# A change to a kernel

A Trainium2 kernel in raw Bass. Each change is traced through the code before it is run; then its result is given, and at the end why.

## The inputs

From the reference program:

~~~python
D_MODEL = 1024
BATCH = 1
SEQ = 512
DEPTH = 1
CHUNK = 64
PLE_DIM = 256
SG_BLOCK = 128
SG_GROUPS = 4
SG_WIDTH = 512
SG_GROUP_CH = SG_WIDTH // SG_GROUPS
SB_HEADS = 8
SB_HEAD_DIM = 64
SB_WIDTH = SB_HEADS * SB_HEAD_DIM
SB_QBLOCK = 128
IN_SIZES = (SG_WIDTH, SG_WIDTH, SB_WIDTH, SB_WIDTH, SB_WIDTH, D_MODEL, D_MODEL)
IN_PROJ_WIDTH = 2 * SG_WIDTH + 3 * SB_WIDTH + 2 * D_MODEL
IN_SPLITS = (SG_WIDTH, 2 * SG_WIDTH, 2 * SG_WIDTH + SB_WIDTH, 2 * SG_WIDTH + 2 * SB_WIDTH,
             2 * SG_WIDTH + 3 * SB_WIDTH, 2 * SG_WIDTH + 3 * SB_WIDTH + D_MODEL)
N_EXPERTS = 64
N_GROUPS = 8
TOPK_GROUPS = 4
TOP_K = 8
EXPERT_FF = 256
SHARED_FF = 256
ROUTED_SCALE = 2.5
MOE_BLOCK = 128
LN_EPS = 1e-5
DEEPNORM_ALPHA = (2.0 * DEPTH) ** 0.25
DEEPNORM_BETA = (8.0 * DEPTH) ** -0.25
kernel_name = "hybrid_sgmlp_stickbreak_moe_deepnorm"
_drawn_inputs = setup_inputs
def setup_inputs(seed: int = 0) -> dict:
    key = jax.random.key(seed)
    ks = jax.random.split(key, 26)
    L = DEPTH
    D = D_MODEL
    def nrm(k, shape, scale):
        return jax.random.normal(k, shape, jnp.float32) * scale
    return {
        "x": nrm(ks[0], (BATCH, SEQ, D), 1.0),
        "p": nrm(ks[1], (DEPTH, BATCH, SEQ, PLE_DIM), 1.0),
        "ln_in_g": 1.0 + nrm(ks[2], (D,), 0.02),
        "ln_in_b": nrm(ks[3], (D,), 0.02),
        "w_in": nrm(ks[4], (L, D, IN_PROJ_WIDTH), D ** -0.5),
        "sg_ln_g": 1.0 + nrm(ks[5], (L, SG_WIDTH), 0.02),
        "sg_ln_b": nrm(ks[6], (L, SG_WIDTH), 0.02),
        "sg_w_s": nrm(ks[7], (L, SG_GROUPS, SG_BLOCK, SG_BLOCK), SG_BLOCK ** -0.5),
        "sg_b_s": 1.0 + nrm(ks[8], (L, SG_GROUPS, SG_BLOCK), 0.1),
        "w_branch_a": nrm(ks[9], (L, SG_WIDTH, D), SG_WIDTH ** -0.5),
        "w_branch_b": nrm(ks[10], (L, SB_WIDTH, D), SB_WIDTH ** -0.5),
        "w_out": nrm(ks[11], (L, D, D), D ** -0.5 * DEEPNORM_BETA),
        "ln1_g": 1.0 + nrm(ks[12], (L, D), 0.02),
        "ln1_b": nrm(ks[13], (L, D), 0.02),
        "router_w": nrm(ks[14], (L, D, N_EXPERTS), D ** -0.5),
        "router_bias": nrm(ks[15], (L, N_EXPERTS), 0.01),
        "moe_w_gate": nrm(ks[16], (L, N_EXPERTS, D, EXPERT_FF), D ** -0.5),
        "moe_w_up": nrm(ks[17], (L, N_EXPERTS, D, EXPERT_FF), D ** -0.5),
        "moe_w_down": nrm(ks[18], (L, N_EXPERTS, EXPERT_FF, D), EXPERT_FF ** -0.5 * DEEPNORM_BETA),
        "sh_w_gate": nrm(ks[19], (L, D, SHARED_FF), D ** -0.5),
        "sh_w_up": nrm(ks[20], (L, D, SHARED_FF), D ** -0.5),
        "sh_w_down": nrm(ks[21], (L, SHARED_FF, D), SHARED_FF ** -0.5 * DEEPNORM_BETA),
        "ple_w_proj": nrm(ks[22], (L, PLE_DIM, D), PLE_DIM ** -0.5 * DEEPNORM_BETA),
        "ple_w_gate": nrm(ks[23], (L, D, D), D ** -0.5),
        "ln2_g": 1.0 + nrm(ks[24], (L, D), 0.02),
        "ln2_b": nrm(ks[25], (L, D), 0.02),
    }
def setup_inputs(seed=0):
    import zlib
    import numpy as np
    out = dict(_drawn_inputs(seed))
    spreads = {}
    factors = {'sg_ln_g': 3.49, 'sg_ln_b': 3.434, 'ln2_g': 2.854, 'ln2_b': 2.807}
    for name, (base, spread) in spreads.items():
        noise = np.random.default_rng([zlib.crc32(name.encode()), seed]).standard_normal(out[name].shape)
        drawn = base * np.exp(spread * noise) if base else spread * noise
        out[name] = __import__('jax').numpy.asarray(drawn.astype(out[name].dtype))
    for name, factor in factors.items():
        out[name] = (out[name] * factor).astype(out[name].dtype)
    return out
~~~

## The kernel

This version passes the check below. Parts that the changes do not touch are left out, as marked.

~~~python
from contextlib import ExitStack
from dataclasses import dataclass
import concourse.bass as bass
from concourse import mybir
P = 128
D = 1024
SEQ = 512
NT = SEQ // P
KD = D // P
SG = 512
SGG = 4
HEADS = 8
# ... lines 13 to 165 left out
class NormSemaphores:
    def __init__(self, nc, ctx):
        def sem(name):
            return ctx.enter_context(nc.semaphore(f"norm_{name}"))
# ... lines 170 to 173 left out
        self.scaled, self.gained, self.normed, self.turned = sem("scaled"), sem("gained"), sem("normed"), sem("turned")
# ... lines 175 to 177 left out
class RowNorm:
    SPREAD = 5
    def __init__(self, nc, m, ps, s, banks=(0,)):
        self.nc, self.m, self.ps, self.s, self.banks = nc, m, ps, s, banks
        self.before = s.norms * NT
        self.affine_count = 16 * (s.norms + 1)
        s.norms += 1
    def load_gain(self, sp, gain):
        sp.dma_start(self.m.ln_g[:], gain.partition_broadcast(P)).then_inc(self.s.gain_in, 16)
# ... lines 187 to 196 left out
    def keep_shift(self, act):
        act.wait_ge(self.s.normed, self.before + 1)
        self.nc.scalar.activation(self.m.ln_b[:], self.spread_view(), ACT.Copy).then_inc(self.s.shift_in, 16)
    def load_affine(self, sp, gain, bias):
        sp.dma_start(self.m.ln_g[:], gain.partition_broadcast(P)).then_inc(self.s.gain_in, 16)
        sp.dma_start(self.m.ln_b[:], bias.partition_broadcast(P)).then_inc(self.s.shift_in, 16)
    def store(self, sp, t, rows):
        sp.wait_ge(self.s.normed, self.before + t + 1)
        sp.dma_start(rows[t * P:(t + 1) * P, :], self.m.x[:, t]).then_inc(self.s.rows_out, 16)
    def stored(self, sp):
        sp.wait_ge(self.s.rows_out, 16 * (self.before + NT))
# ... lines 208 to 220 left out
    def deviate(self, act, t):
        act.wait_ge(self.s.moments, self.before + t + 1)
        deviation(self.nc, self.m, t).then_inc(self.s.rooted, 1)
    def finish(self, dve, t):
        dve.wait_ge(self.s.rooted, self.before + t + 1)
        scale_and_shift(self.nc, self.m, lambda ins: self.chained(dve, ins), t).then_inc(self.s.stats_done, 1)
    def centre(self, act, t):
        m = self.m
        act.wait_ge(self.s.stats_done, self.before + t + 1)
        self.nc.scalar.activation(m.x[:, t], m.x[:, t], ACT.Identity, bias=m.nmr[:, t],
                                  scale=m.rstd[:, t]).then_inc(self.s.scaled, 1)
    def gain(self, dve, t):
        m = self.m
        if t == 0:
            dve.wait_ge(self.s.gain_in, self.affine_count)
        dve.wait_ge(self.s.scaled, self.before + t + 1)
        self.nc.vector.tensor_tensor(m.x[:, t], m.x[:, t], m.ln_g[:], ALU.mult).then_inc(self.s.gained, 1)
    def shift(self, pool, t):
        m = self.m
        if t == 0:
            pool.wait_ge(self.s.shift_in, self.affine_count)
        pool.wait_ge(self.s.gained, self.before + t + 1)
        self.nc.gpsimd.tensor_tensor(m.x[:, t], m.x[:, t], m.ln_b[:], ALU.add).then_inc(self.s.normed, 1)
    def finish_on_vector(self, dve, t, spread=False):
        nc, m, s, count = self.nc, self.m, self.s, self.before + t + 1
        shift = self.spread_view() if spread else m.ln_b[:]
        dve.wait_ge(s.gain_in, self.affine_count)
        dve.wait_ge(s.moments, count)
        nc.vector.scalar_tensor_tensor(out=m.x[:, t], in0=m.x[:, t], scalar=m.mv[:, t, 0:1], in1=m.ln_g[:],
                                       op0=ALU.subtract, op1=ALU.mult).then_inc(s.scaled, 1)
        dve.wait_ge(s.rooted, count)
        nc.vector.reciprocal(m.rstd[:, t], m.rstd[:, t]).then_inc(s.stats_done, 1)
        dve.wait_ge(s.scaled, count)
        dve.wait_ge(s.stats_done, count)
        if t:
            dve.wait_ge(s.normed, count - 1)
        if spread:
            dve.wait_ge(s.spread, 1)
        else:
            dve.wait_ge(s.shift_in, self.affine_count)
        dve.sem_inc(s.gained, 1)
        nc.vector.scalar_tensor_tensor(out=m.x[:, t], in0=m.x[:, t], scalar=m.rstd[:, t], in1=shift,
                                       op0=ALU.mult, op1=ALU.add).then_inc(s.normed, 1)
# ... lines 264 to 266 left out
    def turn(self, pe, t):
        b = self.banks[t % len(self.banks)]
        pe.wait_ge(self.s.normed, self.before + t + 1)
        if t >= len(self.banks):
            pe.wait_ge(self.s.lo_done, self.before + t + 1 - len(self.banks))
# ... lines 272 to 275 left out
    def high_part(self, act, t):
        act.wait_ge(self.s.turned, self.before + t + 1)
        self.nc.scalar.activation(self.m.act_hi[:, :, t * P:(t + 1) * P], self.view(t),
                                  ACT.Copy).then_inc(self.s.hi_done, 1)
    def low_part(self, dve, t):
        m = self.m
        dve.wait_ge(self.s.hi_done, self.before + t + 1)
# ... lines 283 to 374 left out
class FirstExperts:
    def __init__(self, nc, m, ctx, a, acc_odd_dram):
        def sem(name):
            return ctx.enter_context(nc.semaphore(f"moe_{name}"))
# ... lines 379 to 389 left out
    def clear(self, pool, q):
        self.nc.gpsimd.memset(self.m.xg[q][:], 0.0).then_inc(self.cleared, 1)
    def store_zeros(self, pool):
        pool.wait_ge(self.cleared, 1)
        for t in range(NT):
            self.nc.gpsimd.dma_start(self.acc_odd[t * P:(t + 1) * P, :], self.m.xg[0][:]).then_inc(self.put[1], 16)
class MergedTurn:
    BANKS = (3, 5)
    def __init__(self, nc, m, ps, ctx):
        self.nc, self.m, self.ps = nc, m, ps
        self.turned, self.hi_done, self.lo_done, self.rows_in = (
            ctx.enter_context(nc.semaphore(f"merged_{n}")) for n in ("turned", "hi_done", "lo_done", "rows_in"))
# ... lines 402 to 420 left out
def mix_stage(nc, m, ps, stack, norm_semaphores, a, h0, ring, merged_turn, CAP):
# ... lines 422 to 439 left out
    norm = RowNorm(nc, m, ps, norm_semaphores, banks=(3, 5))
# ... lines 441 to 456 left out
    def sync(sp):
        def load_rows(t):
            sp.dma_start(m.x[:, t], a["x"][0][t * P:(t + 1) * P, :]).then_inc(norm_semaphores.rows_in[t], 16)
# ... lines 460 to 486 left out
    def tensor(pe):
# ... lines 488 to 512 left out
        def first_unit(between):
            for i in range(2):
                w_hi, w_lo = ring.hi(i), ring.lo(i)
                rows = [(m.act_hi[:, 4 * i + k, 0:P], m.act_lo[:, 4 * i + k, 0:P]) for k in range(4)]
                if i == 0:
                    pe.wait_ge(norm_semaphores.hi_done, 1)
# ... lines 519 to 526 left out
                if i == 0:
                    pe.wait_ge(norm_semaphores.lo_done, 1)
# ... lines 529 to 559 left out
        for t, between in ((1, 2), (2, 3), (3, None)):
            pe.wait_ge(norm_semaphores.lo_done, t + 1)
# ... lines 562 to 782 left out
    def vector(dve):
# ... lines 784 to 788 left out
        def rows_statistics(t):
            dve.wait_ge(norm_semaphores.rows_in[t], 16)
            norm.statistics(dve, t)
        rows_statistics(0)
        norm.finish_on_vector(dve, 0, spread=True)
# ... lines 794 to 797 left out
        norm.finish_on_vector(dve, 1)
# ... lines 799 to 801 left out
        norm.finish_on_vector(dve, 2)
        rows_statistics(3)
        norm.low_part(dve, 2)
        norm.finish_on_vector(dve, 3)
# ... lines 806 to 892 left out
                    chained(nc.vector.tensor_tensor_scan(m.stick[:, b, 0:n][:, ::-1], m.sig_neg[:, b, 0:n][:, ::-1],
                                                         m.sig_neg[:, b, 0:n][:, ::-1], 1.0, ALU.mult, ALU.bypass))
                    nc.vector.tensor_tensor(m.sig_pos[s % 4][:, 0:n], m.sig_pos[s % 4][:, 0:n],
                                            m.stick[:, b, 1:n + 1], ALU.mult).then_inc(a_ready, 1)
            if p % 2 == 0 and p >= 2:
                merge(p // 2 - 1)
            for i in SPLIT_AFTER_PAIR.get(p, ()):
                ring.split_lo(dve, i)
        low_yb(NT - 1)
        for g in range(8, 16):
            merge(g)
            for i in SPLIT_AFTER_GATE.get(g, ()):
                ring.split_lo(dve, i)
            if g == 14:
                ring.split_lo(dve, 23)
                merged_turn.low_part(dve, 0)
        ring.split_lo(dve, 24)
        merged_turn.low_part(dve, 1)
    return Stage(sync, tensor, scalar, vector, gpsimd)
def out_stage(nc, m, ps, stack, norm_semaphores, a, h0, h1, ring, merged_turn, routing, early):
    MAIN = (7, 2)
    FIRST = DENSE_PIECES - 4
    def sem(name):
        return stack.enter_context(nc.semaphore(f"out_{name}"))
    summed, added = sem("summed"), sem("added")
    for half in range(2):
        ring.freed[FIRST + half], ring.freed[FIRST + 2 + half] = (summed, 2 * NT - 1), (summed, 2 * NT)
    norm = RowNorm(nc, m, ps, norm_semaphores, banks=(0,))
    routing.rows_stored = (norm_semaphores.rows_out, 16 * (norm.before + NT))
    routing.row_norm, routing.products_done = norm, (summed, 2 * NT)
    def sync(sp):
        routing.load_router(sp)
        sp.wait_ge(*ring.freed[FIRST - 1])
        norm.load_affine(sp, a["ln1_g"][0], a["ln1_b"][0])
        early.load_gate_up(sp, Expert(0, 0, 0))
        ring.load(sp, FIRST + 4)
        ring.load(sp, FIRST + 5)
        sp.wait_ge(merged_turn.lo_done, NT)
        early.load_gate_up(sp, Expert(0, 0, 1))
        for t in range(NT):
            if t == NT - 1:
                sp.wait_ge(ring.lo_split, FIRST + 6)
                routing.load_down(sp)
            norm.store(sp, t, h1)
    def tensor(pe):
        for u in range(2 * NT):
            t, c = divmod(u, 2)
            if c == 0:
                pe.wait_ge(merged_turn.lo_done, t + 1)
            if u >= 2:
                pe.wait_ge(added, u - 1)
            elif u == 1:
                pe.wait_ge(*merged_turn.all_merged)
            for kk in range(KD):
                i = FIRST + 2 * c + kk // 4
                if t == 0 and kk % 4 == 0:
                    ring.ready(pe, i)
                last = product3(nc, ps[:, MAIN[u % 2]], m.act_hi[:, kk, t * P:(t + 1) * P],
                                m.act_lo[:, kk, t * P:(t + 1) * P], ring.hi(i)[:, kk % 4],
                                ring.lo(i)[:, kk % 4], kk == 0, kk == KD - 1)
            last.then_inc(summed, 1)
            if c == 1:
                if t + 2 < NT:
                    merged_turn.turn(pe, t + 2)
                if t >= 1:
                    norm.turn(pe, t - 1)
        pe.wait_ge(norm_semaphores.lo_done, norm.before + 2)
        routing.gate_up(pe, 0)
        norm.turn(pe, NT - 1)
        routing.gate_up(pe, 1, 0, 4)
        pe.wait_ge(norm_semaphores.lo_done, norm.before + NT)
    def scalar(act):
        ring.split_hi(act, FIRST + 3)
        for t in range(NT):
            if t + 2 < NT:
                merged_turn.high_part(act, t + 2)
            if t == NT - 1:
                routing.split_router_high(act)
                ring.split_hi(act, FIRST + 4)
                ring.split_hi(act, FIRST + 5)
# ... lines 973 to 980 stand in the diff
        for t in range(NT):
            for c in range(2):
                u = 2 * t + c
                if u == 2 * NT - 2:
                    routing.split_router_low(dve)
                if u == 2 * NT - 1:
                    ring.split_lo(dve, FIRST + 4)
                    ring.split_lo(dve, FIRST + 5)
                dve.wait_ge(summed, u + 1)
                row = m.x[:, t, c * 512:(c + 1) * 512]
                last = nc.vector.scalar_tensor_tensor(out=row, in0=row, scalar=ALPHA, in1=ps[:, MAIN[u % 2]],
                                                      op0=ALU.mult, op1=ALU.add).then_inc(added, 1)
                dve.wait_ge(added, u + 1)
# ... lines 994 to 1015 stand in the diff
    TURN, SUM = (4, 0), (5, 1, 5, 5)
    ADDED = (0, 0, 1, 3)
    ALL = slice(NT * NE, (NT + 1) * NE)
    GU_PIECE = DENSE_PIECES
    def __init__(self, nc, m, ps, ctx, a, ring, acc_dram, acc_odd_dram):
        def sem(name):
            return ctx.enter_context(nc.semaphore(f"route_{name}"))
        self.nc, self.m, self.ps, self.a, self.ring = nc, m, ps, a, ring
        self.acc, self.acc_odd = acc_dram, acc_odd_dram
        self.router_in, self.down_in = sem("router_in"), sem("down_in")
        self.router_hi, self.router_split, self.logits, self.logits_out, self.logits_turned, self.scored = (
            sem("router_hi"), sem("router_split"), sem("logits"), sem("logits_out"), sem("logits_turned"), sem("scored"))
        self.picked, self.counted, self.peak_ready = sem("picked"), sem("counted"), sem("peak_ready")
        self.weighed = sem("weighed")
        self.gu_sum, self.silu_out, self.h_ready = sem("gu_sum"), sem("silu_out"), sem("h_ready")
        self.turned, self.hT_ready, self.summed, self.acc_ready = (sem("turned"), sem("hT_ready"), sem("summed"),
                                                                   sem("acc_ready"))
        self.chain, self.index_base, self.rows_out = sem("chain"), sem("index_base"), sem("rows_out")
        self.links = 0
    def load_router(self, sp):
        m, a = self.m, self.a
        sp.dma_start(m.router[:], a["router_w"][0].rearrange("(p k) n -> p k n", p=P)).then_inc(self.router_in, 16)
        sp.dma_start(m.r_bias[:], a["router_bias"][0].partition_broadcast(P)).then_inc(self.router_in, 16)
    def load_down(self, sp):
        sp.dma_start(self.m.sh_down[:], self.a["sh_w_down"][0].rearrange("(p j) n -> p (j n)", p=P)) \
          .then_inc(self.down_in, 16)
    def set_tags(self, pool):
        nc, m = self.nc, self.m
        for t in range(NT):
            nc.gpsimd.memset(m.tags[:, t, :, 0:1], float(t * P))
            nc.gpsimd.iota(m.tags[:, t, :, 1:2], pattern=[[0, NE], [0, 1]], base=0, channel_multiplier=1,
                           allow_small_or_imprecise_dtypes=True)
            last = nc.gpsimd.memset(m.tags[:, t, :, 2:3], -FAR)
        last.then_inc(self.index_base, 1)
    def score(self, pe):
        nc, m, ps = self.nc, self.m, self.ps
        pe.wait_ge(self.router_split, 1)
        for k in range(KD):
            last = product3(nc, ps[0:NE, self.LOGIT], m.r_hi[:, k], m.r_lo[:, k], m.act_hi[:, k], m.act_lo[:, k],
                            k == 0, k == KD - 1)
        last.then_inc(self.logits, 1)
    def turn_scores(self, pe):
        nc, m, ps = self.nc, self.m, self.ps
        pe.wait_ge(self.logits_out, 1)
        for t in range(NT):
            last = nc.tensor.transpose(ps[:, self.SCORE, t * NE:(t + 1) * NE], m.logit[0:NE, t * P:(t + 1) * P],
                                       m.ident[0:NE, 0:NE])
        last.then_inc(self.logits_turned, 1)
    def gate_up(self, pe, t, begin=0, end=KD):
        nc, m, ps, ring = self.nc, self.m, self.ps, self.ring
        for kk in range(begin, end):
            i = self.GU_PIECE + kk // 4
            if t == 0 and kk % 4 == 0:
                ring.ready(pe, i)
            last = product3(nc, ps[:, self.MAIN[t]], m.act_hi[:, kk, t * P:(t + 1) * P],
                            m.act_lo[:, kk, t * P:(t + 1) * P], ring.hi(i)[:, kk % 4],
                            ring.lo(i)[:, kk % 4], kk == 0, kk == KD - 1)
        if end == KD:
            last.then_inc(self.gu_sum, 1)
    def count(self, pe):
        nc, m, ps = self.nc, self.m, self.ps
        pe.wait_ge(self.picked, 1)
        for t in range(NT):
            for o in range(t + 1):
                nc.tensor.matmul(ps[:, self.POS, t * NE:(t + 1) * NE], m.ones_bf[:] if o < t else m.earlier_bf[:],
                                 m.pick_bf[:, o], start=(o == 0), stop=(o == t))
        for o in range(NT):
            last = nc.tensor.matmul(ps[:, self.POS, self.ALL], m.ones_bf[:], m.pick_bf[:, o],
                                    start=(o == 0), stop=(o == NT - 1))
        last.then_inc(self.counted, 1)
    def turn_h(self, pe, t):
        nc, m, ps = self.nc, self.m, self.ps
        pe.wait_ge(self.h_ready, t + 1)
        if t >= 2:
            pe.wait_ge(self.hT_ready, t - 1)
        elif self.TURN[t] == self.LOGIT:
            pe.wait_ge(self.logits_out, 1)
        for j in range(2):
            last = nc.tensor.transpose(ps[:, self.TURN[t % 2], j * P:(j + 1) * P], m.sh_h[:, t, j::2], m.ident[:])
        last.then_inc(self.turned, 1)
# ... lines 1096 to 1183 left out
    def weigh(self, dve):
# ... lines 1185 to 1194 left out
        dve.wait_ge(self.index_base, 1)
# ... lines 1196 to 1220 left out
def experts_stage(nc, m, ps, stack, a, h1, acc_dram, acc_odd_dram, CAP, early, routing, embedding):
# ... lines 1222 to 1231 left out
    gu_in, put, cleared = early.gu_in, early.put, early.cleared
# ... lines 1233 to 1247 left out
    def rounds(eng, body, finish):
# ... lines 1249 to 1251 left out
        with eng.If(peak[0] <= CAP):
            finish(eng)
        with eng.If(peak[0] > CAP):
# ... lines 1255 to 1257 left out
            finish(eng)
# ... lines 1259 to 1271 left out
    def sync(sp):
        def load_gate_up(x):
            for half in range(2):
                sp.wait_ge(gu_lo, 2 * x.it + half - 4 + 1 + 2 * LEAD)
                early.load_half(sp, x, half)
# ... lines 1277 to 1315 left out
    def tensor(pe):
# ... lines 1317 to 1413 left out
        pe.wait_ge(routing.index_base, 1)
# ... lines 1415 to 1534 left out
    def vector(dve):
# ... lines 1536 to 1557 left out
            nc.vector.tensor_reduce(m.found[0:CAP, 0:2, 1], first_two(WEIGHT_COLS), AX, ALU.add).then_inc(found, 2)
        def list_rows(x):
            dve.wait_ge(found, x.it + 1 + LEAD)
            dve.wait_ge(x_turned, x.it - 4 + 1 + LEAD4)
            nc.vector.tensor_scalar(m.get_idx[x.q][0:CAP],
                                    m.found[0:CAP, bass.ds(x.e, 1), 0:1].rearrange("p o c -> p (o c)"),
                                    FAR, None, ALU.add).then_inc(get_ready, 1)
        def split(x, half):
            dve.wait_ge(gu_hi, 2 * x.it + half + 1)
            nc.vector.tensor_tensor(m.w_lo[:, 2 * x.b + half], m.gu_raw[:, 2 * x.b + half],
                                    m.w_hi[:, 2 * x.b + half].bitcast(F32), ALU.subtract).then_inc(gu_lo, 1)
        def split_down(x, at=99):
            dve.wait_ge(dn_hi, x.it + 1)
            nc.vector.tensor_tensor(m.dn_lo[:, x.b], down_raw(x, at), m.dn_hi[:, x.b].bitcast(F32),
                                    ALU.subtract).then_inc(dn_lo, 1)
        def split_x(x):
            dve.wait_ge(x_hi, x.it + 1)
            nc.vector.tensor_tensor(m.xgT_lo[:, x.b].rearrange("p (c n) -> p c n", c=2), x_banks(),
                                    m.xgT_hi[:, x.b].bitcast(F32).rearrange("p (c n) -> p c n", c=2),
                                    ALU.subtract).then_inc(x_lo, 1)
        def times_up(x):
            dve.wait_ge(silu_out, x.it + 1)
            nc.vector.tensor_tensor(m.h[0:CAP, x.b], m.silu[0:CAP, x.b], ps[0:CAP, GU[x.b], FF:2 * FF],
                                    ALU.mult).then_inc(h_ready, 1)
        def split_hT(x):
            dve.wait_ge(hT_hi, x.it + 1)
            nc.vector.tensor_tensor(m.hT_lo[:, x.b], ps[:, HT, 0:2 * CAP], m.hT_hi[:, x.b].bitcast(F32),
                                    ALU.subtract).then_inc(hT_lo, 1)
        def body(r, first):
            if not first:
                one_hot(Expert(r, 0, 0))
                for q in range(4):
                    one_hot(Expert(r, 0, q + 1))
                    find(Expert(r, 0, q))
                    list_rows(Expert(r, 0, q))
                for q in range(2):
                    split(Expert(r, 0, q), 0)
                    split(Expert(r, 0, q), 1)
                split_x(Expert(r, 0, 0))
            def step(x, at=99):
                if at == -1:
                    split_down(x.next(-1), -2)
                    split_hT(x.next(-1))
                    times_up(x)
                    split_down(x, -1)
                    split_hT(x)
                    return
                if at != 0:
                    split(x.next(1), 0)
                if at not in (0, -3, -2):
                    find(x.next(3))
                if not -5 <= at <= -1:
                    one_hot(x.next(5))
                if at != 0:
                    split(x.next(1), 1)
                split_x(x.next(1))
                times_up(x)
                if first and at == 0:
                    routing.add_rows(dve, 2)
                if at != 0:
                    split_hT(x.next(-1))
                    if first and at in (1, 2):
                        dve.wait_ge(routing.rows_out, 32 * at)
                    split_down(x.next(-1))
                if first and at == 1:
                    routing.add_rows(dve, 3)
            all_experts(dve, r, step)
        dve.sem_inc(found, LEAD)
        dve.sem_inc(x_lo, LEAD)
        dve.sem_inc(h_ready, LEAD)
        dve.sem_inc(gu_lo, 2 * LEAD)
        dve.sem_inc(dn_lo, LEAD)
        dve.sem_inc(hT_lo, LEAD)
        dve.sem_inc(located, LEAD)
        split(Expert(0, 0, 0), 0)
        routing.row_norm.low_part(dve, NT - 1)
        split(Expert(0, 0, 0), 1)
        routing.times_up(dve, 0)
        routing.copy_logits(dve)
        routing.pick(dve)
# ... lines 1638 to 1643 stand in the diff
        routing.times_up(dve, 3)
        routing.weigh(dve)
        routing.add_rows(dve, 0)
        find_weights()
        one_hot(Expert(0, 0, 2))
        one_hot(Expert(0, 0, 3))
        split_x(Expert(0, 0, 0))
        for q in (2, 3):
            find(Expert(0, 0, q))
            list_rows(Expert(0, 0, q))
        routing.add_rows(dve, 1)
        split(Expert(0, 0, 1), 0)
        split(Expert(0, 0, 1), 1)
        one_hot(Expert(0, 0, 4))
        rounds(dve, body, embedding.vector)
    def gpsimd(pool):
        last_token = pool.to_reg(SEQ - 1)
        def gather(x):
            pool.wait_ge(get_ready, x.it + 1)
            pool.wait_ge(x_turned, x.it - 4 + 1 + LEAD4)
            pool.sem_inc(passed, 1)
            pool.wait_ge(cleared, 4)
            nc.gpsimd.indirect_dma_start(out=m.xg[x.q][0:CAP], out_offset=None, in_=h1,
                                         in_offset=bass.IndirectOffsetOnAxis(ap=m.get_idx[x.q][0:CAP], axis=0),
                                         bounds_check=last_token, oob_is_err=False).then_inc(got[x.q], 16)
        def scatter(x):
            pool.wait_ge(y_ready, x.it + 1 + LEAD)
            pool.wait_ge(put_ready, x.it + 1)
            pool.wait_ge(put[x.b], 16 * (x.turn2 - 1 + ZEROS[x.b]))
            pool.sem_inc(passed, 1)
            pool.wait_ge(cleared, 4)
            nc.gpsimd.indirect_dma_start(out=(acc_dram, acc_odd_dram)[x.b],
                                         out_offset=bass.IndirectOffsetOnAxis(ap=m.put_idx[x.q][0:CAP], axis=0),
                                         in_=m.y[x.b][0:CAP], in_offset=None, bounds_check=last_token,
                                         oob_is_err=False, compute_op=ALU.add).then_inc(put[x.b], 16)
        def body(r, first):
            if not first:
                for q in range(4):
                    gather(Expert(r, 0, q))
            def step(x, at=99):
                if first and at == 3:
                    pool.wait_ge(routing.rows_out, 16 * NT)
                if at not in (0, 1, 2):
                    scatter(x.next(-3))
                if at not in (0, -3, -2, -1):
                    gather(x.next(3))
            all_experts(pool, r, step)
            scatter(Expert(r, QUADS - 1, 1))
            scatter(Expert(r, QUADS - 1, 2))
            scatter(Expert(r, QUADS - 1, 3))
            for b in range(2):
                pool.wait_ge(put[b], 16 * ((r + 1) * (NE // 2) + ZEROS[b]))
        pool.wait_ge(put[1], 16 * NT)
        pool.wait_ge(*routing.rows_stored)
        early.clear(pool, 2)
        early.clear(pool, 3)
        for q in range(4):
            gather(Expert(0, 0, q))
        rounds(pool, body, embedding.gpsimd)
    return Stage(sync, tensor, scalar, vector, gpsimd, prime)
class Embedding:
    MAIN, TURN, PT = (0, 1), (3, 5), (7, 0)
    def __init__(self, nc, m, ps, ctx, norm_semaphores, a, acc_dram, acc_odd_dram, out):
        def sem(name):
            return ctx.enter_context(nc.semaphore(f"ple_{name}"))
        self.nc, self.m, self.ps, self.a, self.norm_semaphores = nc, m, ps, a, norm_semaphores
        self.acc, self.out = (acc_dram, acc_odd_dram), out
        w = a["ple_w_gate"][0].rearrange("(p k) n -> p k n", p=P)
        self.ring = WeightRing(nc, m, ctx, "ple", [w[:, 4 * half:4 * half + 4, c * 512:(c + 1) * 512]
                                                   for c in range(2) for half in range(2)], m.ple_raw)
        self.p_in, self.pw_in, self.scattered = sem("p_in"), sem("pw_in"), sem("scattered")
        self.rows_in = [sem(f"rows_in{t}") for t in range(NT)]
        self.p_turned, self.pT_ready, self.p_sum, self.p_out = sem("p_turned"), sem("pT_ready"), sem("p_sum"), sem("p_out")
        self.row_sum, self.turned, self.hi_done, self.lo_done = (sem("row_sum"), sem("turned"), sem("hi_done"),
                                                                 sem("lo_done"))
        self.summed, self.gate_ready, self.gate_used, self.added = (sem("summed"), sem("gate_ready"),
                                                                    sem("gate_used"), sem("added"))
    def begin(self):
        self.norm = RowNorm(self.nc, self.m, self.ps, self.norm_semaphores)
        self.links = None
    def turned_view(self, t):
        b = self.TURN[t % 2]
        return self.ps[:, b:b + 2].rearrange("p b (k n) -> p (b k) n", n=P)
    def load_p(self, sp):
        sp.dma_start(self.m.p[:], self.a["p"][0, 0].rearrange("(t p) d -> p t d", p=P)).then_inc(self.p_in, 16)
    def load_p_weights(self, sp):
        sp.dma_start(self.m.p_w[:], self.a["ple_w_proj"][0].rearrange("(p j) n -> p (j n)", p=P)).then_inc(self.pw_in, 16)
    def load_weights(self, sp, i):
        self.ring.load(sp, i)
    def sync(self, sp):
        m = self.m
        sp.wait_ge(self.scattered, 1)
        for t in range(NT):
            sp.dma_start(m.x[:, t], self.acc[0][t * P:(t + 1) * P, :]).then_inc(self.rows_in[t], 16)
            sp.dma_start(m.x_odd[t // 2][:, t % 2], self.acc[1][t * P:(t + 1) * P, :]).then_inc(self.rows_in[t], 16)
            if t == 0:
                self.load_weights(sp, 3)
        self.norm.load_affine(sp, self.a["ln2_g"][0], self.a["ln2_b"][0])
        for t in range(NT):
            self.norm.store(sp, t, self.out)
        self.norm.stored(sp)
    def turn_p(self, pe):
        m = self.m
        pe.wait_ge(self.p_in, 16)
        for pair, bank in enumerate(self.PT):
            for t in (2 * pair, 2 * pair + 1):
                for j in range(2):
                    cols = j * 2 * P + t % 2 * P
                    last = self.nc.tensor.transpose(self.ps[:, bank, cols:cols + P], m.p[:, t, j::2], m.ident[:])
            last.then_inc(self.p_turned, 1)
    def copy_turned_p(self, act):
        for pair, bank in enumerate(self.PT):
            act.wait_ge(self.p_turned, pair + 1)
            self.nc.scalar.activation(self.m.pT[:, :, 2 * pair * P:2 * (pair + 1) * P],
                                      self.ps[:, bank].rearrange("p (j n) -> p j n", n=2 * P),
# ... lines 1759 to 1766 stand in the diff
            pe.wait_ge(self.row_sum, t + 1)
            if t >= 2:
                pe.wait_ge(self.lo_done, t - 1)
            b = self.TURN[t % 2]
            for k in range(KD):
                last = nc.tensor.transpose(ps[:, b + k // 4, (k % 4) * P:(k % 4 + 1) * P], m.x[:, t, k::KD], m.ident[:])
            last.then_inc(self.turned, 1)
        pe.wait_ge(self.pw_in, 16)
        for u in range(2 * NT):
            t, c = divmod(u, 2)
            if u == 0:
                pe.wait_ge(self.pT_ready, 2)
            if u >= 2:
                pe.wait_ge(self.p_out, u - 1)
            for j in range(2):
                last = nc.tensor.matmul(ps[:, MAIN[c]], m.pT[:, j, t * P:(t + 1) * P],
                                        m.p_w[:, j * D + c * 512:j * D + (c + 1) * 512],
                                        start=(j == 0), stop=(j == 1))
            last.then_inc(self.p_sum, 1)
            if u == 6:
                turn(0)
        for u in range(2 * NT):
            t, c = divmod(u, 2)
            if u < 2:
                pe.wait_ge(self.p_out, 2 * NT - 1 + u)
            else:
                pe.wait_ge(self.gate_ready, u - 1)
            if u == 0:
                pe.wait_ge(self.hi_done, 1)
                ring.ready(pe, 0)
                ring.ready(pe, 1)
                for kk in range(KD):
                    nc.tensor.matmul(ps[:, MAIN[0]], m.act_hi[:, kk, 0:P], ring.hi(kk // 4)[:, kk % 4],
                                     start=(kk == 0), stop=False)
                for kk in range(KD):
                    nc.tensor.matmul(ps[:, MAIN[0]], m.act_hi[:, kk, 0:P], ring.lo(kk // 4)[:, kk % 4],
                                     start=False, stop=False)
                pe.wait_ge(self.lo_done, 1)
                for kk in range(KD):
                    last = nc.tensor.matmul(ps[:, MAIN[0]], m.act_lo[:, kk, 0:P], ring.hi(kk // 4)[:, kk % 4],
                                            start=False, stop=(kk == KD - 1))
                last.then_inc(self.summed, 1)
                turn(1)
                continue
            if c == 0:
                pe.wait_ge(self.lo_done, t + 1)
            for kk in range(KD):
                i = 2 * c + kk // 4
                if t == 0 and kk % 4 == 0:
                    ring.ready(pe, i)
                last = product3(nc, ps[:, MAIN[c]], m.act_hi[:, kk, t * P:(t + 1) * P],
                                m.act_lo[:, kk, t * P:(t + 1) * P], ring.hi(i)[:, kk % 4],
                                ring.lo(i)[:, kk % 4], kk == 0, kk == KD - 1)
            last.then_inc(self.summed, 1)
            if c == 0 and t + 1 < NT:
                turn(t + 1)
    def scalar(self, act):
        nc, m, ps, ring = self.nc, self.m, self.ps, self.ring
        def copy_pp(u):
            t, c = divmod(u, 2)
            act.wait_ge(self.p_sum, u + 1)
            nc.scalar.activation(m.pp[:, t, c * 512:(c + 1) * 512], ps[:, self.MAIN[c]],
                                 ACT.Copy).then_inc(self.p_out, 1)
        def high_part(t):
            act.wait_ge(self.turned, t + 1)
            nc.scalar.activation(m.act_hi[:, :, t * P:(t + 1) * P], self.turned_view(t),
                                 ACT.Copy).then_inc(self.hi_done, 1)
        ring.split_hi(act, 0)
        copy_pp(0)
        ring.split_hi(act, 1)
        copy_pp(1)
        copy_pp(2)
        ring.split_hi(act, 2)
        copy_pp(3)
        copy_pp(4)
        copy_pp(5)
        copy_pp(6)
        high_part(0)
        copy_pp(7)
        ring.split_hi(act, 3)
        for t in range(NT):
            for u in (2 * t, 2 * t + 1):
                act.wait_ge(self.summed, u + 1)
                if u >= 2:
                    act.wait_ge(self.added, u - 1)
                nc.scalar.activation(m.gate_out[:, u % 2], ps[:, self.MAIN[u % 2]],
                                     ACT.Sigmoid).then_inc(self.gate_ready, 1)
# ... lines 1854 to 1861 stand in the diff
            self.links = self.norm_semaphores.links
        self.norm_semaphores.links = self.links
        def add_rows(t):
            dve.wait_ge(self.rows_in[t], 32)
            nc.vector.tensor_tensor(m.x[:, t], m.x[:, t], m.x_odd[t // 2][:, t % 2], ALU.add).then_inc(self.row_sum, 1)
        def low_part(t):
            dve.wait_ge(self.hi_done, t + 1)
            nc.vector.tensor_tensor(m.act_lo[:, :, t * P:(t + 1) * P], self.turned_view(t),
                                    m.act_hi[:, :, t * P:(t + 1) * P].bitcast(F32),
                                    ALU.subtract).then_inc(self.lo_done, 1)
        ring.split_lo(dve, 0)
        ring.split_lo(dve, 1)
        add_rows(0)
        ring.split_lo(dve, 2)
        low_part(0)
        add_rows(1)
        ring.split_lo(dve, 3)
        for t in range(NT):
            for c in range(2):
                u = 2 * t + c
                cols = slice(c * 512, (c + 1) * 512)
                if c == 0:
                    dve.wait_ge(self.row_sum, t + 1)
                dve.wait_ge(self.p_out, u + 1)
                dve.wait_ge(self.gate_ready, u + 1)
                nc.vector.tensor_tensor(m.gate_out[:, c], m.gate_out[:, c], m.pp[:, t, cols],
                                        ALU.mult).then_inc(self.gate_used, 1)
                if c == 0 and t + 1 < NT:
                    low_part(t + 1)
                dve.wait_ge(self.gate_used, u + 1)
                nc.vector.tensor_tensor(m.x[:, t, cols], m.x[:, t, cols], m.gate_out[:, c],
                                        ALU.add).then_inc(self.added, 1)
                dve.wait_ge(self.added, u + 1)
# ... lines 1895 to 1905 stand in the diff
    acc_dram = nc.dram_tensor("residual_rows", [SEQ, D], F32, kind="Internal").ap()
    acc_odd_dram = nc.dram_tensor("odd_rows", [SEQ, D], F32, kind="Internal").ap()
    m = Memory(nc, (nc.sbuf_base + 31) // 32 * 32, CAP)
    with ExitStack() as ctx:
        ps = ctx.enter_context(nc.psum_tensor("ps", [P, 8, 512], F32))
        norm = NormSemaphores(nc, ctx)
        ring = WeightRing(nc, m, ctx, "dense", dense_pieces(a), [m.raw[:, i] for i in range(NRAW)])
        merged_turn = MergedTurn(nc, m, ps, ctx)
        early = FirstExperts(nc, m, ctx, a, acc_odd_dram)
        routing = Routing(nc, m, ps, ctx, a, ring, acc_dram, acc_odd_dram)
        embedding = Embedding(nc, m, ps, ctx, norm, a, acc_dram, acc_odd_dram, out[0])
        mix = mix_stage(nc, m, ps, ctx, norm, a, h0, ring, merged_turn, CAP)
        out_rows = out_stage(nc, m, ps, ctx, norm, a, h0, h1, ring, merged_turn, routing, early)
        experts = experts_stage(nc, m, ps, ctx, a, h1, acc_dram, acc_odd_dram, CAP, early, routing, embedding)
        block = ctx.enter_context(nc.Block())
        @block.sync
        def _(sp):
            mix.sync(sp)
            out_rows.sync(sp)
            experts.sync(sp)
        @block.tensor
        def _(pe):
            experts.prime(pe)
            mix.tensor(pe)
            out_rows.tensor(pe)
            experts.tensor(pe)
        @block.scalar
        def _(act):
            mix.scalar(act)
            out_rows.scalar(act)
            experts.scalar(act)
        @block.vector
        def _(dve):
            mix.vector(dve)
            out_rows.vector(dve)
            experts.vector(dve)
        @block.gpsimd
        def _(pool):
            mix.gpsimd(pool)
            out_rows.gpsimd(pool)
            experts.gpsimd(pool)
_INS = ["x", "p", "ln_in_g", "ln_in_b", "w_in", "sg_ln_g", "sg_ln_b", "sg_w_s", "sg_b_s", "w_branch_a", "w_branch_b",
        "w_out", "ln1_g", "ln1_b", "router_w", "router_bias", "moe_w_gate", "moe_w_up", "moe_w_down", "sh_w_gate",
        "sh_w_up", "sh_w_down", "ple_w_proj", "ple_w_gate", "ln2_g", "ln2_b"]
def kernel(**inputs):
    import numpy as _np
    import concourse.bacc as _bacc
    from concourse import mybir as _mybir
    from concourse.bass_utils import run_bass_kernel_spmd as _run
    nc = _bacc.Bacc("TRN2", target_bir_lowering=False, num_devices=1)
    arrays, args = {}, {}
    for name in _INS:
        v = _np.ascontiguousarray(inputs[name])
        arrays[f"in_{name}"] = v
        args[name] = nc.dram_tensor(f"in_{name}", v.shape, _mybir.dt.from_np(v.dtype), kind="ExternalInput").ap()
    out = nc.dram_tensor("out_h", [1, SEQ, D], F32, kind="ExternalOutput").ap()
    encoder_block(nc, args, out)
    r = _run(nc, [arrays], core_ids=[0])
    return r.results[0]["out_h"]
~~~

## The check

Each version is built for the chip and then run in the instruction-level simulator with its race detector on. The run must end, and the outputs must be finite and agree with the reference within bounds. A version can fail by a data race, a semaphore race, a deadlock, NaN or inf, wrong values, a read of memory that it has not written, or a refusal by the build. The simulator fills memory that was never written with NaN and refuses most reads of bytes that still belong to an earlier tile.

## Change 1, to the kernel above

~~~diff
--- before.py
+++ after.py
@@ -973,8 +973,6 @@
             if t >= 1:
                 norm.high_part(act, t - 1)
             norm.deviate(act, t)
-            if t < NT - 1:
-                norm.centre(act, t)
     def vector(dve):
         ring.split_lo(dve, FIRST + 3)
         dve.wait_ge(merged_turn.rows_in, 16 * NT)
@@ -994,22 +992,15 @@
                 norm.half_statistics(dve, t, c)
             if t + 2 < NT:
                 merged_turn.low_part(dve, t + 2)
-            if t == NT - 1:
-                norm.finish_on_vector(dve, t)
-            else:
-                norm.finish(dve, t)
+            norm.finish_on_vector(dve, t)
             if t >= 1:
                 norm.low_part(dve, t - 1)
-            if t < NT - 1:
-                norm.gain(dve, t)
     def gpsimd(pool):
-        for t in range(NT - 1):
-            norm.shift(pool, t)
-            if t == 1:
-                early.clear(pool, 0)
-                early.store_zeros(pool)
-                early.clear(pool, 1)
-                routing.set_tags(pool)
+        pool.wait_ge(norm_semaphores.normed, norm.before + 2)
+        early.clear(pool, 0)
+        early.store_zeros(pool)
+        early.clear(pool, 1)
+        routing.set_tags(pool)
     return Stage(sync, tensor, scalar, vector, gpsimd)
 class Routing:
     LOGIT, SCORE, MAIN, POS = 0, 3, (5, 6, 1, 2), 7
@@ -1638,6 +1629,7 @@
         routing.times_up(dve, 1)
         routing.times_up(dve, 2)
         routing.place(dve)
+        dve.wait_ge(routing.index_base, 1)
         one_hot(Expert(0, 0, 0))
         one_hot(Expert(0, 0, 1))
         find_rows()
@@ -1759,8 +1751,6 @@
                                       ACT.Copy).then_inc(self.pT_ready, 1)
     def gpsimd(self, pool):
         pool.sem_inc(self.scattered, 1)
-        for t in range(NT - 1):
-            self.norm.shift(pool, t)
     def tensor(self, pe):
         nc, m, ps, ring, MAIN = self.nc, self.m, self.ps, self.ring, self.MAIN
         def turn(t):
@@ -1854,8 +1844,6 @@
                 if u == 2 * t and t + 1 < NT:
                     high_part(t + 1)
             self.norm.deviate(act, t)
-            if t < NT - 1:
-                self.norm.centre(act, t)
     def vector(self, dve):
         nc, m, ps, ring = self.nc, self.m, self.ps, self.ring
         if self.links is None:
@@ -1895,11 +1883,7 @@
                 self.norm.half_statistics(dve, t, c)
                 if c == 0 and t + 2 < NT:
                     add_rows(t + 2)
-            if t == NT - 1:
-                self.norm.finish_on_vector(dve, t)
-            else:
-                self.norm.finish(dve, t)
-                self.norm.gain(dve, t)
+            self.norm.finish_on_vector(dve, t)
 def encoder_block(nc, a, out, CAP=SLOTS):
     h0 = nc.dram_tensor("h0_rows", [SEQ, D], F32, kind="Internal").ap()
     h1 = nc.dram_tensor("h1_rows", [SEQ, D], F32, kind="Internal").ap()
~~~

### Trace

1. The diff, in order.
 - Hunk 1: the out-stage `scalar` loses `norm.centre(act, t)` for t = 0..2, and with it ACT's wait on `stats_done` and its `scaled` increments.
 - Hunk 2: the out-stage `vector` runs `finish_on_vector` for all four t, dropping `finish` and `gain`. Pool drops `shift` for t = 0..2 and waits once for `normed >= before + 2`, then clears xg[0], stores zeros, clears xg[1] and sets tags.
 - Hunk 3: the experts `vector` gains `dve.wait_ge(routing.index_base, 1)` before the first `one_hot`.
 - Hunks 4 to 6: Embedding drops Pool's `shift`, ACT's `centre` and DVE's `finish`/`gain`, and uses `finish_on_vector` for every t.

2. Counts. With `before` = B, trip t of `finish_on_vector` gives one increment each to `scaled`, `stats_done`, `gained` and `normed`. The old path gave the same four, from ACT, DVE, DVE and Pool. Four rows therefore still add four to each. In trip 0 the waits counted from B are `moments >= B+1`, `rooted >= B+1`, `scaled >= B+1`, `stats_done >= B+1`; trip 3 needs B+4. DVE's own earlier instructions supply `scaled` and `stats_done`. Trip t > 0 waits for `normed >= B+t`, now from DVE's preceding trip. No wait needs an increment that was removed.

3. Could a wait now be met by different increments? In the printed helpers every `normed` in these stages now comes from DVE, one instruction at a time, each later trip waiting for the earlier one. The old mixture of Pool and DVE is gone. `gained` comes from `dve.sem_inc`, which is sequencer-only, but its only printed waiter, `shift`, is no longer called here.

4. Arithmetic and operands. The two instructions compute (x - mean) * g, then times rstd plus b. `deviation` leaves a root and `reciprocal` inverts `m.rstd[:, t]`, as the old t = 3 trip did. `m.x`, `ln_g`, `ln_b`, `mv` and `rstd` are SBUF operands and the scalars are [P,1]. The Trainium skill's VectorE page says a same-engine read after write needs a semaphore: the second instruction has `wait_ge(s.scaled, count)` for x and `wait_ge(s.stats_done, count)` for rstd. `nmr` is no longer read by the printed path.

5. Does the first write to x[:, t] hit the statistics reads? `dve.wait_ge(s.moments, count)` stands before it, so the aggregate exists and the row was consumed. The body of `half_statistics` is left out, but its call still precedes the finish and its moments still gate it.

6. Deadlock in the out stage. DVE trip 1 waits for `rooted >= B+2`. ACT reaches deviate(1) after merged high_part(3) and norm.high_part(0). The latter needs PE norm.turn(0), issued after u = 3 and merged turn(3). u = 3 needs `added >= 2`, given in trip 0, and norm.turn(0) needs `normed >= B+1`, given by DVE trip 0. Trip 2 needs norm.turn(1), whose `lo_done >= B+1` comes from low_part(0) at the end of DVE trip 1. Trip 3 needs norm.turn(2) and `lo_done >= B+2`, from low_part(1) in trip 2. The old `finish` waited for the same `rooted`, so the chain gets shorter and has no cycle.

7. Deadlock in Embedding. DVE at t waits for `rooted`; ACT gets there after gates 2t and 2t+1 and high_part(t+1). PE turn(t+1) needs `row_sum >= t+2`: add_rows(0) and add_rows(1) precede the loop, and add_rows(t+2) is issued at c = 0 of trip t. For t = 3 there is no further turn. `gain_in` and `shift_in` come from `load_affine` on SP, which waits for no row of this norm. It terminates.

8. ACT loses the `stats_done` wait. Does something behind it lean on that? At t = 3 ACT runs `split_router_high` and two `ring.split_hi`. Before that, deviate(2) waited for `moments >= B+3`, so DVE's low parts of merged rows 2 and 3 are already behind it. Between moments(2) and the old finish(2) there is no other DVE work on trip 2, since t + 2 < NT is false. Nothing besides the finish itself drops out.

9. Pool's start. Previously clear(0) followed shift(1), hence `gained` from gain(1), which was issued after norm.low_part(0). Now `normed >= B+2` can come before low_part(0). That instruction reads the turned PSUM bank and writes act_lo columns 0..127, while Pool writes xg[0], xg[1] and tags and reads xg[0]. act_lo stays live for routing, but the memory map is left out, so an overlap cannot be read from the printed lines; the printed uses suggest separate live buffers. The ACT side, high_part(0) and deviate(1), is still behind `rooted` and thus behind `normed`.

10. The removed shift(2) also published Pool's earlier compute work: `normed >= B+3` from Pool followed clears and tags. Which consumers lose that edge? DVE's `one_hot` gets the new wait on `index_base`, posted by the last memset of `set_tags`. `weigh` keeps its own `index_base` wait, and PE has one as well. Gathers wait for `cleared >= 4`, and the zeros are covered by `pool.wait_ge(put[1], 16 * NT)`. `index_base` is on the last Pool instruction; the GPSIMD page warns that consecutive Pool instructions are no barrier between Q7 cores. Completion of the last one however needs all eight cores, and each core works through its queue in order, so earlier shares are finished by then.

11. Could Pool constants from the mix stage be read earlier, in `pick`, `place` or PE's `count`? Their bodies or initialisation are left out in part. `count` reads `ones_bf` and `earlier_bf` after `picked`; who writes those is not printed. This is the part that cannot be closed; the new wait stands exactly before the first use the removed edge seems to have covered.

12. Could the new wait hang? Pool posts `index_base` once `normed` reaches B+2, in the out stage, before any experts work. DVE has issued all its out-stage trips by then, so no circle exists.

13. Stores and reloads. SP's `norm.store` waits for `normed >= B+t+1`, now DVE's final write. The reload of `ln_g`/`ln_b` for ln2 follows the SP stores of all four out rows, so all readers are finished. `pool.wait_ge(*routing.rows_stored)` is intact.

14. Weighing: every count balances, no cycle appears, and the arithmetic is the existing trip-3 path. The riskiest access is DVE's read in `one_hot` of Pool-written data after Pool's `normed` increments vanished; `dve.wait_ge(routing.index_base, 1)` closes it. The remaining doubt is a data race with a Pool constant or overlay in unprinted lines. The forecast is a pass.

Verdict before the run: it passes the check (chance of passing: 77 in 100).

### Result

The version passed the check. It also gave the right result on a Trainium2 chip.

## Why change 1 passed

A near version failed with a data race:

~~~text
RaceCondition: Single-core race (core 0)
READ(slots_86) without proper synchronization with prior op WRITE(slots_86) which is Pool instruction #20, but this READ is only synchronized with Pool instructions through #19.
Prior Instruction I-9811 :  PL Iota out=[dt.float32@slots_86_set:[[640, 128], [64, 8], [1, 32]]] pattern=[[128, 4], [8, 2], [1, 8], [32, 4]] base=0 channel_multiplier=0 
Current Instruction I-8555 : DVE TensorTensor wait:S[moe_located]>=1 out=[dt.bfloat16@onehot_141_set:[[1024, 128], [1, 512]]] in=[dt.float32@slots_86_set:[[640, 128], [0, 4], [1, 128]], dt.float32@slot_of_114_set:[[256, 128], [64, 4], [0, 128]]] op=AluOpType.is_equal  update:S[moe_hot_ready]++1
~~~

From that version to this one:

~~~diff
--- before.py
+++ after.py
@@ -1630,4 +1630,5 @@
         routing.times_up(dve, 2)
         routing.place(dve)
+        dve.wait_ge(routing.index_base, 1)
         one_hot(Expert(0, 0, 0))
         one_hot(Expert(0, 0, 1))
~~~

Change 1 takes the row shifts off Pool. Before, `finish_on_vector` for the last row waited `dve.wait_ge(s.normed, count - 1)`, and Pool's `shift` of row 2 met it. That shift was issued after `routing.set_tags(pool)`, so the wait also ordered earlier Pool writes before DVE's later reads. After the change DVE raises `normed` itself, and the wait says nothing about Pool.

The first call that the added wait stands before is `one_hot(Expert(0, 0, 0))`. The added `dve.wait_ge(routing.index_base, 1)` gives the order back: the last memset of `set_tags` posts `index_base`.

The near version differs only by lacking that line. Its message names the pair: Pool's I-9811, an Iota writing `slots_86`, instruction #20, and DVE's I-8555, an `is_equal` TensorTensor reading `slots_86` after `S[moe_located]>=1`, synchronized only through #19. That its output is `onehot_141` makes it likely a `one_hot` call; which call is not named. `weigh` has its own `index_base` wait, but it is called after the first two `one_hot` calls.

The message supplies the rule: the read needs a wait that covers the Pool write. Where the Iota is issued is not printed; the passing run shows that the wait covers it.

The trace in hindsight. The forecast was right. Step 10 decided it: it saw that removing Pool's shift of row 2 takes away an order on earlier Pool work, and that `one_hot` gets it back through `index_base`. The counts in steps 2, 6, 7 and 8 recompute as stated. Step 11 rested on left-out lines and guessed that the wait stands where the lost edge mattered; the near version's message bears this out, with `slots_86` as the buffer. Step 9's overlap doubt also rested on the unprinted memory map; the passing run settles it for the checker. The trace did not name the Iota, whose lines are not printed.

To carry over. When work moves off an engine, check each wait on its semaphore for other writes of that engine that it also ordered, such as a constant table, and find the line that orders their first reader now.
